# A change to a kernel

A Trainium2 kernel in Tile. Each change is traced through the code before it is run; then its result is given, and at the end why.

## The inputs

From the reference program:

~~~python
D_MODEL = 1024
BATCH = 1
SEQ = 1024
DEPTH = 1
CHUNK = 64
N_MEM = 256
GDN_HEAD_DIM = 128
GDN_WIDTH = D_MODEL
GDN_HEADS = GDN_WIDTH // GDN_HEAD_DIM
CONV_WIDTH = 4
GLA_HEADS = 4
GLA_KEY_WIDTH = D_MODEL // 2
GLA_VAL_WIDTH = D_MODEL
GLA_KEY_DIM = GLA_KEY_WIDTH // GLA_HEADS
GLA_VAL_DIM = GLA_VAL_WIDTH // GLA_HEADS
GLA_GATE_RANK = 16
GLA_GATE_TAU = 16.0
XATTN_HEADS = 4
XATTN_HEAD_DIM = D_MODEL // XATTN_HEADS
D_FF = 4 * D_MODEL
NORM_EPS = 1e-6
IN_SIZES = (GDN_WIDTH, GDN_WIDTH, GDN_WIDTH, GDN_WIDTH, GDN_HEADS, GDN_HEADS,
            GLA_KEY_WIDTH, GLA_KEY_WIDTH, GLA_VAL_WIDTH, GLA_VAL_WIDTH, GLA_GATE_RANK,
            D_MODEL, D_MODEL)
IN_WIDTH = 4 * GDN_WIDTH + 2 * GDN_HEADS + 2 * GLA_KEY_WIDTH + 2 * GLA_VAL_WIDTH + GLA_GATE_RANK + 2 * D_MODEL
kernel_name = "hybrid_gdn_gla_gated_merge_xattn_sqrelu"
_drawn_inputs = setup_inputs
def setup_inputs(seed: int = 0) -> dict:
    key = jax.random.key(seed)
    ks = iter(jax.random.split(key, 32))
    nrm = lambda shape, scale: jax.random.normal(next(ks), shape, jnp.float32) * scale
    gain = lambda n: 1.0 + nrm((DEPTH, n), 0.02)
    a_log = jnp.log(jax.random.uniform(next(ks), (DEPTH, GDN_HEADS), jnp.float32, 1.0, 16.0))
    dt = jnp.exp(jax.random.uniform(next(ks), (DEPTH, GDN_HEADS), jnp.float32, np.log(1e-3), np.log(1e-1)))
    dt_bias = dt + jnp.log(-jnp.expm1(-dt))
    return {
        "x": nrm((BATCH, SEQ, D_MODEL), 1.0),
        "mem": nrm((BATCH, N_MEM, D_MODEL), 1.0),
        "norm_mix_g": gain(D_MODEL),
        "w_in": nrm((DEPTH, D_MODEL, IN_WIDTH), D_MODEL ** -0.5),
        "gdn_conv_w": nrm((DEPTH, CONV_WIDTH, 3 * GDN_WIDTH), CONV_WIDTH ** -0.5),
        "gdn_a_log": a_log,
        "gdn_dt_bias": dt_bias,
        "gdn_norm_g": gain(GDN_HEAD_DIM),
        "gla_w_gate2": nrm((DEPTH, GLA_GATE_RANK, GLA_KEY_WIDTH), GLA_GATE_RANK ** -0.5),
        "gla_b_gate": nrm((DEPTH, GLA_KEY_WIDTH), 0.1),
        "gla_norm_g": gain(GLA_VAL_DIM),
        "w_branch_gdn": nrm((DEPTH, GDN_WIDTH, D_MODEL), GDN_WIDTH ** -0.5),
        "w_branch_gla": nrm((DEPTH, GLA_VAL_WIDTH, D_MODEL), GLA_VAL_WIDTH ** -0.5),
        "w_out": nrm((DEPTH, D_MODEL, D_MODEL), D_MODEL ** -0.5),
        "norm_xattn_g": gain(D_MODEL),
        "norm_mem_g": gain(D_MODEL),
        "xattn_wq": nrm((DEPTH, D_MODEL, D_MODEL), D_MODEL ** -0.5),
        "xattn_wk": nrm((DEPTH, D_MODEL, D_MODEL), D_MODEL ** -0.5),
        "xattn_wv": nrm((DEPTH, D_MODEL, D_MODEL), D_MODEL ** -0.5),
        "xattn_wo": nrm((DEPTH, D_MODEL, D_MODEL), D_MODEL ** -0.5),
        "norm_mlp_g": gain(D_MODEL),
        "mlp_w1": nrm((DEPTH, D_MODEL, D_FF), D_MODEL ** -0.5),
        "mlp_w2": nrm((DEPTH, D_FF, D_MODEL), D_FF ** -0.5),
        "norm_final_g": 1.0 + nrm((D_MODEL,), 0.02),
    }
def setup_inputs(seed=0):
    import zlib
    import numpy as np
    out = dict(_drawn_inputs(seed))
    spreads = {}
    factors = {'norm_mix_g': 3.325,
     'gdn_norm_g': 8.0,
     'gla_b_gate': 3.995,
     'gla_norm_g': 8.0,
     'norm_xattn_g': 8.0,
     'norm_mem_g': 8.0,
     'norm_mlp_g': 14.066,
     'norm_final_g': 8.426}
    for name, (base, spread) in spreads.items():
        noise = np.random.default_rng([zlib.crc32(name.encode()), seed]).standard_normal(out[name].shape)
        drawn = base * np.exp(spread * noise) if base else spread * noise
        out[name] = __import__('jax').numpy.asarray(drawn.astype(out[name].dtype))
    for name, factor in factors.items():
        out[name] = (out[name] * factor).astype(out[name].dtype)
    return out
~~~

## The kernel

This version passes the check below. Parts that the changes do not touch are left out, as marked.

~~~python
from collections import deque
from contextlib import ExitStack
import numpy as np
import concourse.bass as bass
import concourse.tile as tile
from concourse import mybir
from concourse.masks import make_identity
F32 = mybir.dt.float32
F32R = mybir.dt.float32r
AF = mybir.ActivationFunctionType
ALU = mybir.AluOpType
AX = mybir.AxisListType
MUL, ADD, SUB = ALU.mult, ALU.add, ALU.subtract
P = 128
D = 1024
T = 1024
NB = 8
MEM = 256
GH = 8
LH = 4
XH = 4
EPS = 1e-6
HALF = 512
NEG = -1.0e30
URGENT = 4000
NFILL = 5
EARLY = 2
def c3(t):
    return t.rearrange("p (c t) -> p c t", t=P)
def bcol(t, n):
    return t.rearrange("p (c t) -> p c t", t=1).broadcast_to([P, t.shape[1], n])
class Layer:
    def __init__(self, ctx, tc, a):
        self.ctx, self.tc, self.nc, self.a = ctx, tc, tc.nc, a
        self.n = 0
        self.dense = deque()
    def name(self, s):
        self.n += 1
        return f"{s}_{self.n}"
    def pool(self, ctx, name, side, bufs=1):
        return ctx.enter_context(self.tc.tile_pool(name=name, bufs=bufs, side=side, reuse_waits="tile"))
    def til(self, pool, shape, tag, dt=F32, bufs=None):
        kw = {} if bufs is None else {"bufs": bufs}
        return pool.tile(list(shape), dt, tag=tag, name=self.name(tag), **kw)
    def psd(self):
        return self.ps.tile([P, HALF], F32, tag="d", name=self.name("pd"), bufs=4)
    def pss(self):
        return self.ps.tile([P, HALF], F32, tag="s", name=self.name("ps"), bufs=4)
    def urgent(self):
        return self.tc.high_priority(offset=URGENT)
    def push(self, name, gen):
        self.dense.append((name, gen))
    def fill(self, n):
        while n > 0 and self.dense:
            try:
                next(self.dense[0][1])
                n -= 1
            except StopIteration:
                self.dense.popleft()
    def until(self, name):
        while any(k == name for k, _ in self.dense):
            self.fill(1)
    def drain(self):
        while self.dense:
            self.fill(1)
    def mm3(self, out, pairs):
        nc = self.nc
        n = len(pairs)
        for i, ((lh, ll), (rh, rl)) in enumerate(pairs):
            nc.tensor.matmul(out, lh, rh, start=(i == 0), stop=False)
            yield
            nc.tensor.matmul(out, lh, rl, start=False, stop=False)
            yield
            nc.tensor.matmul(out, ll, rh, start=False, stop=(i == n - 1))
            yield
    def all3(self, out, pairs):
        for _ in self.mm3(out, pairs):
            pass
    def pairs_fm(self, w, c0, act, half, m=P, ks=range(NB)):
        hi, lo = act[half]
        return [((w[0][:, k, c0:c0 + m], w[1][:, k, c0:c0 + m]), (hi[:, k, :], lo[:, k, :])) for k in ks]
    def pairs_tm(self, act, tb, w, ks=range(NB)):
        hi, lo = act[tb // 4]
        ts = slice((tb % 4) * P, (tb % 4 + 1) * P)
        return [((hi[:, k, ts], lo[:, k, ts]), (w[0][:, k, :], w[1][:, k, :])) for k in ks]
    def g_fm(self, getw, cols, act, evict, m=P):
        w = getw()
        for j, c0 in enumerate(cols):
            for half in range(2):
                pt = self.psd()
                yield from self.mm3(pt[:m], self.pairs_fm(w, c0, act, half, m))
                with self.urgent():
                    evict(j, half, pt)
    def rsqrt(self, pool, v, n):
        nc = self.nc
        y = self.til(pool, [P, 8], "rs_y", bufs=2)[:, :n]
        t = self.til(pool, [P, 8], "rs_t", bufs=2)[:, :n]
        o = self.til(pool, [P, 8], "rs_o", bufs=3)[:, :n]
        nc.gpsimd.tensor_tensor(y, v, self.mhalf[:, :n], ALU.pow)
        nc.vector.tensor_tensor(t, y, y, MUL)
        nc.vector.tensor_tensor(t, t, v, MUL)
        nc.vector.tensor_scalar(t, t, -0.5, 1.5, MUL, ADD)
        nc.vector.tensor_tensor(o, y, t, MUL)
        return o
    def split(self, raw, hi, lo, lo_eng=None):
        nc = self.nc
        nc.scalar.activation(hi, raw, AF.Copy)
        (lo_eng or nc.gpsimd).tensor_tensor(lo, raw, hi.bitcast(F32), SUB)
    def wunit(self, wp, src, shape, lo_eng=None, bufs=2, raws=3):
        nc = self.nc
        with self.urgent():
            hi = self.til(wp, [P] + shape, "whi", F32R, bufs=bufs)
            lo = self.til(wp, [P] + shape, "wlo", F32R, bufs=bufs)
            st = shape[0] // 2
            for i in range(2):
                s = (slice(None), slice(i * st, (i + 1) * st))
                raw = self.til(wp, [P, st] + shape[1:], "raw", bufs=raws)
                nc.sync.dma_start(raw, src[s])
                self.split(raw, hi[s], lo[s], lo_eng)
        return hi, lo
    def transpose4(self, srcs):
        pt = self.pss()
        for i, s in enumerate(srcs):
            self.nc.tensor.transpose(pt[:, i * P:(i + 1) * P], s, self.ident)
        return pt
    def slot(self, name, shape=(2, NB, HALF), dt=F32R):
        pool = self.bp if name[0] == "A" else self.bp2
        return self.til(pool, (P,) + shape, name, dt, bufs=1)
    def act(self, name):
        t = self.slot(name)
        return t[:, 0], t[:, 1]
    def colsum(self, out, src, n):
        for i in range(n):
            self.nc.tensor.matmul(out[:, i:i + 1], src[:, i * P:(i + 1) * P], self.ones, start=True, stop=True)
    def rms_cols(self, pool, acc, n, scale=1.0 / D):
        pt = self.pss()
        self.colsum(pt, acc, n)
        v = self.til(pool, [P, 16], "n_v", bufs=2)[:, :n]
        self.nc.vector.tensor_scalar(v, pt[:, :n], scale, EPS, MUL, ADD)
        return self.rsqrt(pool, v, n)
    def rows_of(self, r, n):
        pt = self.pss()
        for i in range(n):
            self.nc.tensor.matmul(pt[:, i * P:(i + 1) * P], r[:, i:i + 1].broadcast_to([P, P]), self.ident,
                                  start=True, stop=True)
        return pt
    def sumsq_add(self, pool, acc, blk, src, eng, tag, bufs):
        nc = self.nc
        if blk == 0:
            nc.scalar.activation(acc, src, AF.Square)
            return
        q = self.til(pool, [P, HALF], tag, bufs=bufs)[:, :src.shape[1]]
        nc.scalar.activation(q, src, AF.Square)
        eng.tensor_tensor(acc, acc, q, ADD)
    def scaled_split(self, pool, src, g, rb, hi, lo, lo_eng, tag, bufs):
        q = self.til(pool, [P, HALF], tag, bufs=bufs)
        self.nc.vector.scalar_tensor_tensor(q, src, g, rb, MUL, MUL)
        self.split(q, hi, lo, lo_eng)
    def consts(self):
        nc, a = self.nc, self.a
        cp = self.cp = self.pool(self.ctx, "const", "left")
        self.ident = self.til(cp, [P, P], "ident")
        make_identity(self.tc.nc, self.ident)
        self.mhalf = self.til(cp, [P, 16], "mhalf")
        nc.vector.memset(self.mhalf, -0.5)
        self.ones = self.til(cp, [P, 1], "ones")
        nc.vector.memset(self.ones, 1.0)
        cols = self.til(cp, [P, 56], "cols")
        nc.scalar.dma_start(cols, a["cols"])
        self.g_mix, self.g_x = cols[:, 0:8], cols[:, 8:16]
        self.g_mem, self.g_mlp = cols[:, 16:24], cols[:, 24:32]
        self.b_gate, self.g_fin = cols[:, 32:36], cols[:, 48:56]
        self.a_log, self.dt_bias = cols[:, 39:40], cols[:, 40:41]
        gh = self.til(cp, [P, 3], "ghalf")
        nc.vector.tensor_scalar(gh, cols[:, 36:39], 0.5, None, MUL)
        self.g_gdn, self.g_gla = gh[:, 0:1], gh[:, 1:3]
        self.convw = self.til(cp, [P, 24, 4], "convw")
        nc.scalar.dma_start(self.convw, a["convw"])
        self.tm = self.til(cp, [P, NB, 2, GH], "tm")
        self.geg = self.til(cp, [P, NB, GH], "geg")
        self.gneg = self.til(cp, [P, NB, GH], "gneg")
    def phase0(self, wp):
        nc, a = self.nc, self.a
        with ExitStack() as ctx:
            sp = self.pool(ctx, "p0", "right")
            mraw = self.til(sp, [P, NB, MEM], "mraw", bufs=1)
            mT = self.til(sp, [P, 2, NB, MEM], "mT", F32R, bufs=1)
            with self.urgent():
                for i in range(2):
                    nc.scalar.dma_start(mraw[:, 4 * i:4 * i + 4], a["memT"][:, 4 * i:4 * i + 4])
                for k in range(NB):
                    g = self.g_mem[:, k:k + 1]
                    nc.scalar.activation(mT[:, 0, k], mraw[:, k], AF.Copy, scale=g)
                    nc.vector.scalar_tensor_tensor(mT[:, 1, k], mraw[:, k], g, mT[:, 0, k].bitcast(F32), MUL, SUB)
            xs = []
            for half in range(2):
                x = self.til(sp, [P, NB, HALF], "x", bufs=2)
                for k in range(0, NB, 2):
                    nc.scalar.dma_start(x[:, k:k + 2], a["xT"][:, k:k + 2, half * HALF:(half + 1) * HALF])
                xs.append(x)
            def sums(src, w):
                acc = self.til(sp, [P, HALF], "acc", bufs=3)[:, :w]
                for k in range(NB):
                    self.sumsq_add(sp, acc, k, src[:, k], nc.vector if k % 2 else nc.gpsimd, "sq", 2)
                return acc
            kv, rm = {}, []
            def project(which, u):
                if u == 0:
                    kv[which] = self.til(sp, [P, 2, NB, MEM], "kv", F32R, bufs=1)
                dst = kv[which]
                w = self.wunit(wp, a[which][u], [NB, 256], nc.vector)
                for j in range(2):
                    pt = self.psd()
                    js = slice(j * P, (j + 1) * P)
                    yield from self.mm3(pt[:, :MEM], [((w[0][:, k, js], w[1][:, k, js]),
                                                       (mT[:, 0, k], mT[:, 1, k])) for k in range(NB)])
                    o = u * 2 + j
                    with self.urgent():
                        nc.scalar.activation(dst[:, 0, o, :], pt[:, :MEM], AF.Copy)
                        nc.vector.tensor_tensor(dst[:, 1, o, :], pt[:, :MEM], dst[:, 0, o, :].bitcast(F32), SUB)
            def fold_q(h):
                kT = kv["wk"]
                w = self.wunit(wp, a["wqT"][h], [2, 1024], nc.vector)
                for fb in range(0, NB, 2):
                    pt = self.psd()
                    for j in range(2):
                        fs = slice((fb + j) * P, (fb + j + 1) * P)
                        yield from self.mm3(pt[:, j * MEM:(j + 1) * MEM],
                                            [((w[0][:, k, fs], w[1][:, k, fs]),
                                              (kT[:, 0, 2 * h + k, :], kT[:, 1, 2 * h + k, :])) for k in range(2)])
                    with self.urgent():
                        st = self.til(sp, [P, 2, MEM], "gst", bufs=3)
                        for j in range(2):
                            nc.vector.tensor_tensor(st[:, j, :], pt[:, j * MEM:(j + 1) * MEM], rm[1], MUL)
                        nc.sync.dma_start(self.Gd[h][:, fb:fb + 2, :], st)
            def fold_o(h):
                vT = kv["wv"]
                w = self.wunit(wp, a["wo"][h], [2, 1024])
                for mb in range(2):
                    ms = slice(mb * P, (mb + 1) * P)
                    for half in range(2):
                        pt = self.psd()
                        s = slice(half * HALF, (half + 1) * HALF)
                        yield from self.mm3(pt, [((vT[:, 0, 2 * h + k, ms], vT[:, 1, 2 * h + k, ms]),
                                                  (w[0][:, k, s], w[1][:, k, s])) for k in range(2)])
                        with self.urgent():
                            st = self.til(sp, [P, 2, MEM], "gst", bufs=3)
                            nc.scalar.activation(st.rearrange("p a b -> p (a b)"), pt, AF.Copy, scale=rm[0][:, mb:mb + 1])
                            for j in range(2):
                                nc.sync.dma_start(self.Ud[half * 2 + j][:, 2 * h + mb, :], st[:, j, :])
            def x_norm(half, acc):
                r = self.rms_cols(sp, acc, 4)
                self.fill(16)
                rb = self.rows_of(r, 4)
                hi, lo = self.hT[half]
                for k in range(NB):
                    self.scaled_split(sp, xs[half][:, k], self.g_mix[:, k:k + 1], rb, hi[:, k], lo[:, k],
                                      nc.gpsimd if k % 2 else nc.vector, "sx", 2)
            for u in range(4):
                self.push(f"K{u}", project("wk", u))
            for h in range(XH):
                self.push(f"Q{h}", fold_q(h))
                if h == 1:
                    self.push_gate(wp, sp, 0, 2, "gst", 3, 3)
            for u in range(4):
                self.push(f"V{u}", project("wv", u))
                self.push(f"O{u}", fold_o(u))
                if u == 0:
                    self.push_gate(wp, sp, 2, 2, "gst", 3, 3)
            self.until("K0")
            macc = sums(mraw, MEM)
            self.until("K2")
            rm.append(self.rms_cols(sp, macc, 2))
            self.until("K3")
            pt = self.rows_of(rm[0], 2)
            rm.append(self.til(sp, [P, MEM], "rmb", bufs=1))
            nc.scalar.activation(rm[1], pt[:, :MEM], AF.Copy)
            acc = [sums(xs[i], HALF) for i in range(2)]
            self.until("Q0")
            x_norm(0, acc[0])
            self.until("Q1")
            x_norm(1, acc[1])
            self.drain()
    def log1p(self, e, w):
        nc = self.nc
        nc.scalar.activation(w, e, AF.Copy, bias=1.0)
        nc.vector.scalar_tensor_tensor(e, w, 1.0, e, SUB, SUB)
        nc.scalar.activation(w, w, AF.Ln)
        nc.vector.tensor_tensor(w, w, e, SUB)
    def g_small(self, wp, sp):
        nc = self.nc
        sm = self.sm = self.til(sp, [96, T], "sm", bufs=1)
        def evict(j, half, pt):
            nc.scalar.activation(sm[:, half * HALF:(half + 1) * HALF], pt[:96], AF.Copy)
        return self.g_fm(lambda: self.wunit(wp, self.a["w_small"], [NB, 96]), [0], self.hT, evict, m=96)
    def decay_rows(self, sp):
        nc, sm = self.nc, self.sm
# ... lines 298 to 302 left out
        nc.scalar.activation(e, e, AF.Exp, scale=-1.0)
        self.log1p(e, l)
        nc.vector.scalar_tensor_tensor(l, y, 0.0, l, ALU.max, ADD)
        na = self.til(sp, [P, 1], "na", bufs=1)[:8]
        nc.scalar.activation(na, self.a_log[:8], AF.Exp)
        nc.vector.tensor_scalar(l, l, na, -1.0, MUL, MUL)
        gb = self.til(sp, [P, T], "g1")[:64]
        nc.gpsimd.memset(gb, 0.0)
        nc.vector.tensor_tensor_scan(gb[0:8], self.mask[:8], l, 0.0, MUL, ADD)
        nc.scalar.dma_start(self.gcd, gb[0:8])
        nc.scalar.activation(gb[32:40], sm[32:40], AF.Tanh, scale=0.5)
        nc.vector.tensor_scalar(gb[32:40], gb[32:40], 0.5, 0.5, MUL, ADD)
        return gb
    def decay_cols(self, gb):
        nc = self.nc
        pt = self.pss()
        for c in range(NB):
            nc.tensor.transpose(pt[:, c * 64:(c + 1) * 64], gb[:, c * P:(c + 1) * P], self.ident[:64, :64])
        nc.vector.tensor_copy(self.tm, pt.rearrange("p (a b c) -> p a b c", b=2, c=32)[:, :, :, 0:GH])
        nc.scalar.activation(self.geg, self.tm[:, :, 0], AF.Exp)
        nc.vector.tensor_scalar(self.gneg, self.geg, -1.0, None, MUL)
    def push_gla_qk(self, wp, sp, h):
        nc = self.nc
        qk = [self.til(sp, [P, T], "qk", bufs=3) for _ in range(2)]
        def evict(j, half, pt):
            nc.scalar.activation(qk[j][:, half * HALF:(half + 1) * HALF], pt, AF.Copy,
                                 scale=(float(P) ** -0.5, 1.0)[j])
        self.push(f"qk{h}", self.g_fm(lambda: self.wunit(wp, self.a["w_gla"][3 * h], [NB, 256]),
                                      [0, P], self.hT, evict))
        return qk
    def push_gla_v(self, wp, sp, h):
        nc = self.nc
        v = self.til(sp, [P, NB, 256], "v", bufs=1)
        def gen():
            w = self.wunit(wp, self.a["w_gla"][3 * h + 1], [NB, 256])
            for g in range(4):
                pt = self.psd()
                for j in range(2):
                    yield from self.mm3(pt[:, j * 256:(j + 1) * 256], self.pairs_tm(self.hT, g * 2 + j, w))
                with self.urgent():
                    nc.scalar.activation(v[:, g * 2:g * 2 + 2, :], pt.rearrange("p (a b) -> p a b", a=2), AF.Copy)
        self.push(f"v{h}", gen())
        return v
    def push_gla_r(self, wp, sp, h):
        nc = self.nc
        sr = self.til(sp, [P, 2, T], "sr", bufs=1)
        def evict(j, half, pt):
            s = slice(half * HALF, (half + 1) * HALF)
            th = self.til(sp, [P, HALF], "th", bufs=1)
            nc.scalar.activation(th, pt, AF.Tanh, scale=0.5)
            nc.vector.scalar_tensor_tensor(sr[:, j, s], th, 1.0, pt, ADD, MUL)
        self.push(f"r{h}", self.g_fm(lambda: self.wunit(wp, self.a["w_gla"][3 * h + 2], [NB, 256]),
                                     [0, P], self.hT, evict))
        return sr
# ... lines 357 to 359 left out
        for half in range(2):
# ... lines 361 to 401 left out
    def gla_scores(self, sp, qd, kd, xc, kdec):
        nc = self.nc
        AT = self.til(sp, [P, NB, P], "AT", bufs=1)
# ... lines 405 to 424 left out
    def gla_scan(self, sp, AT, kdt, qdec, v, ge, nfill):
# ... lines 426 to 428 left out
        S = None
        for c in range(NB):
# ... lines 431 to 437 left out
            if c < NB - 1:
# ... lines 439 to 443 left out
                S = S2
            nc.vector.tensor_copy(o[:, c, :], po[:, :256])
            jk = self.til(sp, [P, 256], "jk", bufs=1)
            nc.scalar.activation(jk, o[:, c, :], AF.Square, scale=1.0 / 16.0, accum_out=ss[:, c:c + 1])
            self.fill(nfill)
        vv = self.til(sp, [P, NB], "vv", bufs=2)
        nc.vector.tensor_scalar(vv, ss, 1.0, EPS, MUL, ADD)
# ... lines 451 to 454 left out
        return o
    def gla_out(self, sp, h, o, sr):
        nc = self.nc
        for j in range(2):
            oT = self.til(sp, [P, T], "ex", bufs=4)
            for g in range(2):
                s = slice(g * HALF, (g + 1) * HALF)
                pt = self.transpose4([o[:, g * 4 + i, j * P:(j + 1) * P] for i in range(4)])
                nc.vector.scalar_tensor_tensor(oT[:, s], pt, self.g_gla[:, j:j + 1], sr[:, j, s], MUL, MUL)
            nc.scalar.dma_start(self.obd[2 * h + j], oT)
    def phase_gla(self, wp):
        nc = self.nc
        with ExitStack() as ctx:
            sp = self.pool(ctx, "pgla", "right", bufs=3)
            self.w2g = self.til(sp, [96, 512], "w2g", bufs=1)
            nc.scalar.dma_start(self.w2g, self.a["w2g"])
            self.mask = self.til(sp, [P, T], "mask", bufs=1)
            nc.gpsimd.memset(self.mask, 1.0)
            nc.gpsimd.memset(self.mask[:, 0:T:P], 0.0)
            self.push("small", self.g_small(wp, sp))
            qk = self.push_gla_qk(wp, sp, 0)
            self.until("small")
            self.fill(24)
            bc = self.gla_gate(sp, 0)
            gb = self.decay_rows(sp)
            self.until("qk0")
            for h in range(LH):
                prep = self.gla_prep(sp, qk, bc)
                v = self.push_gla_v(wp, sp, h)
                sr = self.push_gla_r(wp, sp, h)
                self.until(f"v{h}")
                if h == 0:
                    self.decay_cols(gb)
                self.fill(24)
                AT, kdt = self.gla_scores(sp, *prep[:3], qk[1])
                qdec, ge = qk[0], prep[3]
                self.until(f"r{h}")
                if h < LH - 1:
                    qk = self.push_gla_qk(wp, sp, h + 1)
                else:
                    self.push_gate(wp, sp, 2 * EARLY, 1, "th", 1, 3)
                o = self.gla_scan(sp, AT, kdt, qdec, v, ge, 3)
                if h < LH - 1:
                    self.until(f"qk{h + 1}")
                    bc = self.gla_gate(sp, h + 1)
                self.drain()
                self.gla_out(sp, h, o, sr)
    def push_conv(self, wp, sp, sq, name, blk, src, out):
        nc = self.nc
        def gen():
# ... lines 505 to 507 left out
            for half in range(2):
# ... lines 509 to 514 left out
                s = slice(half * HALF, (half + 1) * HALF)
                with self.urgent():
                    nc.scalar.activation(cin[:, 4 + half * HALF:4 + (half + 1) * HALF], pt, AF.Copy)
                    nc.scalar.activation(acc[:, s], pt, AF.Copy, scale=cw[:, 3:4])
# ... lines 519 to 521 left out
            for g in range(2):
                gs = slice(4 * g, 4 * g + 4)
                th = self.til(sq, [P, HALF], "tg", bufs=3)
                nc.scalar.activation(th, acc[:, g * HALF:(g + 1) * HALF], AF.Tanh, scale=0.5)
                nc.vector.scalar_tensor_tensor(o[:, gs], c3(th), 1.0, c3(acc)[:, gs], ADD, MUL)
        self.push(name, gen())
    def gdn_decay(self, sp, sq, h, st):
        nc = self.nc
        dm = st["dm"] = self.til(sp, [P, NB, P], "dm", bufs=2)
        nc.scalar.dma_start(dm.rearrange("p a b -> p (a b)"), self.gcd[h:h + 1, :].broadcast_to([P, T]))
        gl = self.til(sq, [P, NB], "gl", bufs=2)
        nc.vector.tensor_copy(gl, dm[:, :, 127])
        nc.gpsimd.affine_select(dm, dm, pattern=[[0, NB], [1, P]], compare_op=ALU.is_ge, fill=NEG,
                                base=0, channel_multiplier=-1)
        nc.vector.tensor_tensor(dm, dm, self.tm[:, :, 0, h:h + 1].broadcast_to([P, NB, P]), SUB)
        nc.scalar.activation(dm, dm, AF.Exp)
        ge = st["ge"] = self.til(sq, [P, NB], "gge", bufs=2)
        kf = st["kf"] = self.til(sq, [P, NB], "kf", bufs=2)
        nc.vector.tensor_tensor(kf, gl, self.tm[:, :, 0, h], SUB)
        nc.scalar.activation(kf, kf, AF.Exp)
        nc.scalar.activation(ge, gl, AF.Exp)
    def sumsq(self, sp, pt, ss):
        for i in range(4):
            jk = self.til(sp, [P, P], "jk", bufs=1)
            self.nc.scalar.activation(jk, pt[:, i * P:(i + 1) * P], AF.Square, accum_out=ss[:, i:i + 1])
    def gdn_keys(self, sp, sq, h, st):
        nc = self.nc
        k, dm = st["k"], st["dm"]
        kd = st["kd"] = self.til(sp, [P, NB, P], "kdt", bufs=2)
        ss = self.til(sq, [P, NB], "ssk", bufs=2)
# ... lines 552 to 566 left out
        NT = st["NT"] = self.til(sp, [P, NB, P], "NT", bufs=2)
# ... lines 568 to 576 left out
    def gdn_queries(self, sp, sq, st):
        nc = self.nc
        k, q, dm = st["k"], st["q"], st["dm"]
        AT = st["AT"] = self.til(sq, [P, NB, P], "AT", bufs=2)
# ... lines 581 to 593 left out
    def gdn_subst(self, sp, sq, sts):
        nc = self.nc
        C = self.til(sq, [P, 32, 32], "X", bufs=2)
        nc.gpsimd.memset(C[:, :, 16:32], 0.0)
        for e, st in enumerate(sts):
# ... lines 599 to 605 left out
        X = self.til(sq, [P, 32, 32], "X", bufs=2)
# ... lines 607 to 620 left out
        PT, PF = self.subPT, self.til(sp, [P, 16, P], "PF", bufs=1)
# ... lines 622 to 627 left out
    def gdn_inverse(self, sts, PF, nfill):
        nc = self.nc
        PT = self.subPT
# ... lines 631 to 637 left out
        for k in range(3):
            n, s = 96 - 32 * k, slice(32 + 32 * k, P)
            for NT, u, v in groups:
                pt = self.pss()
                for i in range(4):
                    Z = PT[:, v + i, s] if k == 0 else NT[:, u + i, s]
# ... lines 644 to 651 left out
    def gdn_v(self, sp, st):
        nc = self.nc
        v = st["v"] = self.til(sp, [P, NB, P], "v", bufs=2)
        for g in range(2):
            pt = self.transpose4([st["vT"][:, 4 * g + i, :] for i in range(4)])
            gs = slice(4 * g, 4 * g + 4)
            nc.vector.tensor_tensor(v[:, gs, :], c3(pt), bcol(st["vs"][:, gs], P), MUL)
    def gdn_scan(self, sp, hs, sts, nfill):
        nc = self.nc
        hs = list(zip(hs, sts))
        for h, st in hs:
# ... lines 663 to 707 left out
    def push_gdn_z(self, wp, sp, sq, h, st):
        nc = self.nc
        def evict(j, half, pt):
            if half == 0:
                st["sz"] = self.til(sq, [P, 32, 32], "X", bufs=2).rearrange("p a b -> p (a b)")
            s = slice(half * HALF, (half + 1) * HALF)
            th = self.til(sq, [P, HALF], "tg", bufs=3)
            nc.scalar.activation(th, pt, AF.Tanh, scale=0.5)
            nc.vector.scalar_tensor_tensor(st["sz"][:, s], th, 1.0, pt, ADD, MUL)
        self.push(f"z{h}", self.g_fm(lambda: self.wunit(wp, self.a["w_gdn"][4 * h + 3], [NB, P], raws=2),
                                     [0], self.hT, evict))
    def gdn_norm(self, sp, st):
        nc = self.nc
        v = st["v"]
        vv = self.til(sp, [P, NB], "vv", bufs=2)
        nc.vector.scalar_tensor_tensor(vv, st["ss"], 1.0 / P, st["eq"], MUL, ADD)
        f = self.rsqrt(sp, vv, NB)
        nc.vector.tensor_tensor(v, v, bcol(f, P), MUL)
    def gdn_out(self, h, st):
        nc = self.nc
        for g in range(2):
            s = slice(g * HALF, (g + 1) * HALF)
            pt = self.transpose4([st["v"][:, g * 4 + i, :] for i in range(4)])
            nc.vector.scalar_tensor_tensor(st["sz"][:, s], pt, self.g_gdn, st["sz"][:, s], MUL, MUL)
        nc.scalar.dma_start(self.oad[h], st["sz"])
    def push_gate(self, wp, sp, i, n=1, tag="tg", tbufs=3, raws=2):
        nc, a = self.nc, self.a
        src = a["w_gate2"][i // 2] if n == 2 else a["w_gate"][i - 2 * EARLY]
        def evict(j, half, pt):
            t = self.til(sp, [P, HALF], tag, bufs=tbufs)
            nc.scalar.activation(t, pt, AF.Tanh, scale=0.5)
            nc.scalar.dma_start(self.tgd[i + j][:, half * HALF:(half + 1) * HALF], t)
        self.push(f"g{i}", self.g_fm(lambda: self.wunit(wp, src, [NB, n * P], raws=raws), [j * P for j in range(n)],
                                     self.hT, evict))
    def phase_gdn(self, wp):
        nc, a = self.nc, self.a
        with ExitStack() as ctx:
            sp = self.pool(ctx, "pgdn", "right", bufs=2)
            sq = self.pool(ctx, "pgdn2", "right", bufs=2)
            self.subPT = self.til(sp, [P, 16, P], "subPT", bufs=1)
            nc.gpsimd.memset(self.subPT, 0.0)
            for tag in ("v", "X"):
                self.til(sq, [P, T], tag, bufs=2)
            def push_keys(hs):
                sts = [{}, {}]
                for h, st in zip(hs, sts):
                    st["k"] = self.til(sp, [P, NB, P], "k", bufs=4)
                    self.push_conv(wp, sp, sq, f"k{h}", GH + h, a["w_gdn"][4 * h], lambda acc, st=st: st["k"])
                return sts
# ... lines 757 to 761 left out
            for p in range(GH // 2):
# ... lines 763 to 767 left out
                    def out(acc, st=st):
                        st["vT"] = c3(acc)
                        return st["vT"]
# ... lines 771 to 790 left out
                PF = self.gdn_subst(sp, sq, sts)
# ... lines 792 to 801 left out
                if nxt:
                    for st, h in zip(nxt, (2 * p + 2, 2 * p + 3)):
                        self.gdn_decay(sp, sq, h, st)
                self.gdn_scan(sq, hs, sts, NFILL)
                last, sts = list(zip(hs, sts)), nxt
            self.push_gate(wp, sq, next(gates))
            self.fill(12)
            for h, st in last:
                self.gdn_norm(sq, st)
            self.fill(20)
            for h, st in last:
                self.gdn_out(h, st)
            self.drain()
    def load_T(self, pool, src, dst, ks=range(NB)):
        nc = self.nc
        for k in ks:
            for half in range(2):
                raw = self.til(pool, [P, HALF], "q", bufs=4)
                nc.scalar.dma_start(raw, src[k][:, half * HALF:(half + 1) * HALF])
                self.split(raw, dst[half][0][:, k, :], dst[half][1][:, k, :], nc.vector)
    def wslot(self, src, shape):
        nc, wp = self.nc, self.wp
        i = self.wn % 3
        self.wn += 1
        with self.urgent():
            hi = self.til(wp, [P] + shape, f"hi{i}", F32R, bufs=1)
            lo = self.til(wp, [P] + shape, f"lo{i}", F32R, bufs=1)
            st = shape[0] // 2
            for i in range(2):
                s = (slice(None), slice(i * st, (i + 1) * st))
                raw = self.til(wp, [P, st] + shape[1:], "raw", bufs=2)
                nc.sync.dma_start(raw, src[s])
                self.split(raw, hi[s], lo[s])
        return hi, lo
    def phase_merge(self, sp, obT):
        nc, a = self.nc, self.a
        oaT = [self.act("A0"), self.act("A1")]
        def load(src, tag, bufs):
            t = self.til(sp, [P, HALF], tag, bufs=bufs)
            nc.scalar.dma_start(t, src)
            return t
        def hs(half):
            return slice(half * HALF, (half + 1) * HALF)
        def g_yb(u):
            w = self.wslot(a["w_bgla"][u], [NB, 256])
            for j in range(2):
                blk = 2 * u + j
                for half in range(2):
                    tb = load(self.tgd[8 + blk][:, hs(half)], "acc", 2)
                    pt = self.psd()
                    yield from self.mm3(pt, self.pairs_fm(w, j * P, obT, half))
                    with self.urgent():
                        nc.vector.scalar_tensor_tensor(tb, tb, 1.0, pt, ADD, MUL)
                        nc.scalar.dma_start(self.m1d[blk][:, hs(half)], tb)
        mT = []
        def g_ya(u):
            w = self.wslot(a["w_bgdn"][u], [NB, 256])
            if u == 0:
                mT.extend([self.act("B0"), self.act("B1")])
            for j in range(2):
                blk = 2 * u + j
                for half in range(2):
                    ta = load(self.tgd[blk][:, hs(half)], "acc", 2)
                    m1 = load(self.m1d[blk][:, hs(half)], "e", 3)
                    pt = self.psd()
                    yield from self.mm3(pt, self.pairs_fm(w, j * P, oaT, half))
                    with self.urgent():
                        nc.vector.scalar_tensor_tensor(ta, ta, 1.0, pt, ADD, MUL)
                        nc.vector.tensor_tensor(m1, m1, ta, ADD)
                        self.split(m1, mT[half][0][:, blk, :], mT[half][1][:, blk, :],
                                   nc.vector if blk == NB - 1 else None)
        for u in range(4):
            self.push(f"yb{u}", g_yb(u))
# ... lines 875 to 880 left out
        return mT
    def push_halves(self, src, act, evict):
        ws = {}
        def gen(half, u):
            if half == 0 or u == 0:
                ws[u] = self.wslot(src[u], [NB, 256])
            for j in range(2):
                pt = self.psd()
                yield from self.mm3(pt, self.pairs_fm(ws[u], j * P, act, half))
                with self.urgent():
                    evict(2 * u + j, half, pt)
        for u in range(4):
            self.push(f"H0{u}", gen(0, u))
        for u in range(3, -1, -1):
            self.push(f"H1{u}", gen(1, u))
    def phase_out(self, sp, mT):
        nc, a = self.nc, self.a
        x1 = self.xT = self.slot("A0", (NB, T), F32)
        for half in range(2):
            s = slice(half * HALF, (half + 1) * HALF)
            for k in range(0, NB, 2):
                nc.scalar.dma_start(x1[:, k:k + 2, s], a["xT"][:, k:k + 2, s])
        h2 = self.h2 = {}
        self.acc = [self.til(sp, [P, HALF], "acc", bufs=2) for _ in range(2)]
        def evict(blk, half, pt):
            if half not in h2:
                h2[half] = self.act(("A1", "B0")[half])
            xb = x1[:, blk, half * HALF:(half + 1) * HALF]
            hi, lo = h2[half]
            g = self.g_x[:, blk:blk + 1]
            nc.vector.scalar_tensor_tensor(xb, pt, 0.5, xb, MUL, ADD)
            nc.scalar.activation(hi[:, blk], xb, AF.Copy, scale=g)
            nc.vector.scalar_tensor_tensor(lo[:, blk], xb, g, hi[:, blk].bitcast(F32), MUL, SUB)
            self.sumsq_add(sp, self.acc[half], blk if half == 0 else (blk + 2) % NB, xb, nc.gpsimd, "q", 4)
        self.push_halves(a["w_out"], mT, evict)
        self.drain()
    def phase_attn(self, sp):
# ... lines 918 to 921 left out
        def scales(half):
            r = self.rms_cols(sp, self.acc[half], 4)
            rs[half] = self.til(sp, [P, 2, 4], "rsc", bufs=2)
            for i, f in enumerate((sc, -sc)):
                nc.vector.tensor_scalar(rs[half][:, i], r, f, None, MUL)
        def flush():
            h, g, ps = pend.pop()
            if g not in pT:
                pT[g] = self.act(("B1", "A1")[g])
            for mb in range(2):
                pt = self.transpose4([e[:, mb * P:(mb + 1) * P] for e in ps])
                k = 2 * h + mb
                nc.scalar.activation(pT[g][0][:, k, :], pt, AF.Copy)
                nc.vector.tensor_tensor(pT[g][1][:, k, :], pt, pT[g][0][:, k, :].bitcast(F32), SUB)
# ... lines 936 to 965 left out
        self.acc = [self.til(sp, [P, HALF], "acc", bufs=2) for _ in range(2)]
        def evict(blk, half, pt):
            xb = x2[:, blk, half * HALF:(half + 1) * HALF]
            nc.vector.tensor_tensor(xb, pt, xb, ADD)
            self.sumsq_add(sp, self.acc[half], blk if half == 0 else (blk + 2) % NB, xb, nc.gpsimd, "q", 4)
# ... lines 971 to 978 left out
    def norm_mlp(self, sp, half, n):
        nc = self.nc
        r = self.rms_cols(sp, self.acc[half], 4)
        self.fill(n)
        rb = self.rows_of(r, 4)
        hi, lo = self.h3[half] = self.act(("B0", "B1")[half])
        for k in range(NB):
            self.scaled_split(sp, self.xT[:, k, half * HALF:(half + 1) * HALF], self.g_mlp[:, k:k + 1], rb,
                              hi[:, k], lo[:, k], nc.gpsimd if k % 2 else nc.vector, "q", 4)
    def phase_mlp(self, sp):
# ... lines 989 to 1007 left out
        def down(u, s, acc=None):
# ... lines 1009 to 1037 left out
        fin = self.slot("B0", (NB, T), F32)
# ... lines 1039 to 1047 left out
        self.drain()
        self.final(sp, fin, parts[-1], accs[-1])
    def final(self, sp, fin, s, acc):
        nc = self.nc
        n = s.stop - s.start
        r = self.rms_cols(sp, acc, n // P)
        self.fill(8)
        rb = self.rows_of(r, n // P)[:, :n]
        rs = self.til(sp, [P, HALF], "q", bufs=4)[:, :n]
        nc.scalar.activation(rs, rb, AF.Copy)
        dst = self.a["out"].rearrange("(k p) t -> p k t", p=P)
        for k in range(NB):
            g = self.g_fin[:, k:k + 1]
            o, x = fin[:, k, s], self.xT[:, k, s]
            if k % 4 == 3:
                nc.scalar.activation(o, x, AF.Copy, scale=g)
                nc.gpsimd.tensor_tensor(o, o, rs, MUL)
            else:
                nc.vector.scalar_tensor_tensor(o, x, g, rb, MUL, MUL)
            if k % 2:
                (nc.sync if k % 4 == 1 else nc.scalar).dma_start(dst[:, k - 1:k + 1, s], fin[:, k - 1:k + 1, s])
    def run(self):
        tc = self.tc
        self.ps = self.ctx.enter_context(tc.tile_pool(name="ps", bufs=4, space=bass.MemoryType.PSUM))
        dp = self.ctx.enter_context(tc.tile_pool(name="dram", bufs=1, space=bass.MemoryType.DRAM))
        dt = lambda shape, n: dp.tile(list(shape), F32, tag=n, name=n)
        self.Gd = [dt([P, NB, 256], f"Gd{h}") for h in range(XH)]
        self.Ud = [dt([P, NB, 256], f"Ud{h}") for h in range(4)]
        self.gcd = dt([GH, T], "gcd")
        self.obd = [dt([P, T], f"obd{k}") for k in range(NB)]
        self.oad = [dt([P, T], f"oad{k}") for k in range(NB)]
        self.tgd = [dt([P, T], f"tgd{k}") for k in range(16)]
        self.m1d = [dt([P, T], f"m1d{k}") for k in range(NB)]
        self.consts()
        self.bp = self.pool(self.ctx, "big", "left")
        self.hT = [self.act("A0"), self.act("A1")]
        with tc.manual_schedule(engines={mybir.EngineType.PE}):
            with ExitStack() as ctx:
                wp = self.pool(ctx, "w1", "left")
                self.phase0(wp)
                self.phase_gla(wp)
            with ExitStack() as ctx:
                wp = self.pool(ctx, "w2", "left")
                self.phase_gdn(wp)
                sp = self.pool(self.ctx, "plate", "right")
                self.bp2 = self.pool(self.ctx, "big2", "right")
                obT = [self.act("B0"), self.act("B1")]
                self.load_T(sp, self.obd, obT)
                for i in (14, 15):
                    self.push_gate(wp, sp, i, 1, "acc", 2)
                self.drain()
            self.wp, self.wn = self.pool(self.ctx, "w3", "left"), 0
            for i in (2, 1, 0):
                self.til(self.wp, [P, NB, 256], f"hi{i}", F32R, bufs=1)
                self.til(self.wp, [P, NB, 256], f"lo{i}", F32R, bufs=1)
            mT = self.phase_merge(sp, obT)
            self.phase_out(sp, mT)
            self.phase_attn(sp)
            self.phase_mlp(sp)
def _units(w, cols, n):
    w = w[:, cols]
    width = w.shape[1] // n
    return np.ascontiguousarray(w.reshape(8, P, n, width).transpose(2, 1, 0, 3))
def _rows(w, n):
    r, c = w.shape
    return np.ascontiguousarray(w.reshape(n, r // n // P, P, c).transpose(0, 2, 1, 3))
def _layout(i):
# ... lines 1115 to 1118 left out
    gq, gk, gv, gz, ga, gb, lq, lk, lv, lr, lg, ta, tb = [np.arange(off[j], off[j + 1]) for j in range(13)]
    A = {}
# ... lines 1121 to 1137 left out
    w2g = np.zeros((96, 512), w.dtype)
# ... lines 1139 to 1141 left out
    cols = np.zeros((P, 56), w.dtype)
# ... lines 1143 to 1164 left out
def kernel(**inputs):
# ... lines 1166 to 1169 left out
    for name, v in _layout(inputs).items():
        arrays[f"in_{name}_dram"] = v
        a[name] = nc.dram_tensor(f"in_{name}_dram", v.shape, mybir.dt.from_np(v.dtype), kind="ExternalInput").ap()
    a["out"] = nc.dram_tensor("out_0_dram", (D, T), F32, kind="ExternalOutput").ap()
# ... lines 1174 to 1179 left out
~~~

## The check

Each version is built for the chip and then run in the instruction-level simulator with its race detector on. The run must end, and the outputs must be finite and agree with the reference within bounds. A version can fail by a data race, a semaphore race, a deadlock, NaN or inf, wrong values, a read of memory that it has not written, or a refusal by the build. The simulator fills memory that was never written with NaN and refuses most reads of bytes that still belong to an earlier tile. Tile gives a tile its slot at its first write; tiles of one tag take their slots in the order in which the code first writes them, while other ready work may be reordered; a deadlock over slots is found when the kernel is built.

## Change 1, to the kernel above

~~~diff
--- before.py
+++ after.py
@@ -83,14 +83,15 @@
         hi, lo = act[tb // 4]
         ts = slice((tb % 4) * P, (tb % 4 + 1) * P)
         return [((hi[:, k, ts], lo[:, k, ts]), (w[0][:, k, :], w[1][:, k, :])) for k in ks]
-    def g_fm(self, getw, cols, act, evict, m=P):
+    def g_fm(self, getw, cols, act, evict, m=P, halves_first=False):
         w = getw()
-        for j, c0 in enumerate(cols):
-            for half in range(2):
-                pt = self.psd()
-                yield from self.mm3(pt[:m], self.pairs_fm(w, c0, act, half, m))
-                with self.urgent():
-                    evict(j, half, pt)
+        n = len(cols)
+        for i in range(2 * n):
+            j, half = (i % n, i // n) if halves_first else (i // 2, i % 2)
+            pt = self.psd()
+            yield from self.mm3(pt[:m], self.pairs_fm(w, cols[j], act, half, m))
+            with self.urgent():
+                evict(j, half, pt)
     def rsqrt(self, pool, v, n):
         nc = self.nc
         y = self.til(pool, [P, 8], "rs_y", bufs=2)[:, :n]
@@ -166,7 +167,8 @@
         self.ones = self.til(cp, [P, 1], "ones")
         nc.vector.memset(self.ones, 1.0)
         cols = self.til(cp, [P, 56], "cols")
-        nc.scalar.dma_start(cols, a["cols"])
+        with self.urgent():
+            nc.sync.dma_start(cols, a["cols"])
         self.g_mix, self.g_x = cols[:, 0:8], cols[:, 8:16]
         self.g_mem, self.g_mlp = cols[:, 16:24], cols[:, 24:32]
         self.b_gate, self.g_fin = cols[:, 32:36], cols[:, 48:56]
@@ -175,7 +177,7 @@
         nc.vector.tensor_scalar(gh, cols[:, 36:39], 0.5, None, MUL)
         self.g_gdn, self.g_gla = gh[:, 0:1], gh[:, 1:3]
         self.convw = self.til(cp, [P, 24, 4], "convw")
-        nc.scalar.dma_start(self.convw, a["convw"])
+        nc.sync.dma_start(self.convw, a["convw"])
         self.tm = self.til(cp, [P, NB, 2, GH], "tm")
         self.geg = self.til(cp, [P, NB, GH], "geg")
         self.gneg = self.til(cp, [P, NB, GH], "gneg")
@@ -187,7 +189,7 @@
             mT = self.til(sp, [P, 2, NB, MEM], "mT", F32R, bufs=1)
             with self.urgent():
                 for i in range(2):
-                    nc.scalar.dma_start(mraw[:, 4 * i:4 * i + 4], a["memT"][:, 4 * i:4 * i + 4])
+                    nc.sync.dma_start(mraw[:, 4 * i:4 * i + 4], a["memT"][:, 4 * i:4 * i + 4])
                 for k in range(NB):
                     g = self.g_mem[:, k:k + 1]
                     nc.scalar.activation(mT[:, 0, k], mraw[:, k], AF.Copy, scale=g)
@@ -196,7 +198,7 @@
             for half in range(2):
                 x = self.til(sp, [P, NB, HALF], "x", bufs=2)
                 for k in range(0, NB, 2):
-                    nc.scalar.dma_start(x[:, k:k + 2], a["xT"][:, k:k + 2, half * HALF:(half + 1) * HALF])
+                    nc.sync.dma_start(x[:, k:k + 2], a["xT"][:, k:k + 2, half * HALF:(half + 1) * HALF])
                 xs.append(x)
             def sums(src, w):
                 acc = self.til(sp, [P, HALF], "acc", bufs=3)[:, :w]
@@ -258,28 +260,29 @@
                                       nc.gpsimd if k % 2 else nc.vector, "sx", 2)
             for u in range(4):
                 self.push(f"K{u}", project("wk", u))
+                if u == 1:
+                    self.push_gate(wp, sp, 0, 2, "gst", 3, 3)
             for h in range(XH):
                 self.push(f"Q{h}", fold_q(h))
-                if h == 1:
-                    self.push_gate(wp, sp, 0, 2, "gst", 3, 3)
             for u in range(4):
                 self.push(f"V{u}", project("wv", u))
                 self.push(f"O{u}", fold_o(u))
-                if u == 0:
+                if u == 1:
                     self.push_gate(wp, sp, 2, 2, "gst", 3, 3)
+            acc = [sums(xs[i], HALF) for i in range(2)]
+            macc = sums(mraw, MEM)
             self.until("K0")
-            macc = sums(mraw, MEM)
+            self.fill(16)
+            x_norm(0, acc[0])
+            self.until("K1")
+            self.fill(40)
+            x_norm(1, acc[1])
+            self.until("g0")
+            rm.append(self.rms_cols(sp, macc, 2))
             self.until("K2")
-            rm.append(self.rms_cols(sp, macc, 2))
-            self.until("K3")
             pt = self.rows_of(rm[0], 2)
             rm.append(self.til(sp, [P, MEM], "rmb", bufs=1))
             nc.scalar.activation(rm[1], pt[:, :MEM], AF.Copy)
-            acc = [sums(xs[i], HALF) for i in range(2)]
-            self.until("Q0")
-            x_norm(0, acc[0])
-            self.until("Q1")
-            x_norm(1, acc[1])
             self.drain()
     def log1p(self, e, w):
         nc = self.nc
@@ -309,7 +312,7 @@
         gb = self.til(sp, [P, T], "g1")[:64]
         nc.gpsimd.memset(gb, 0.0)
         nc.vector.tensor_tensor_scan(gb[0:8], self.mask[:8], l, 0.0, MUL, ADD)
-        nc.scalar.dma_start(self.gcd, gb[0:8])
+        nc.sync.dma_start(self.gcd, gb[0:8])
         nc.scalar.activation(gb[32:40], sm[32:40], AF.Tanh, scale=0.5)
         nc.vector.tensor_scalar(gb[32:40], gb[32:40], 0.5, 0.5, MUL, ADD)
         return gb
@@ -461,13 +464,13 @@
                 s = slice(g * HALF, (g + 1) * HALF)
                 pt = self.transpose4([o[:, g * 4 + i, j * P:(j + 1) * P] for i in range(4)])
                 nc.vector.scalar_tensor_tensor(oT[:, s], pt, self.g_gla[:, j:j + 1], sr[:, j, s], MUL, MUL)
-            nc.scalar.dma_start(self.obd[2 * h + j], oT)
+            nc.sync.dma_start(self.obd[2 * h + j], oT)
     def phase_gla(self, wp):
         nc = self.nc
         with ExitStack() as ctx:
             sp = self.pool(ctx, "pgla", "right", bufs=3)
             self.w2g = self.til(sp, [96, 512], "w2g", bufs=1)
-            nc.scalar.dma_start(self.w2g, self.a["w2g"])
+            nc.sync.dma_start(self.w2g, self.a["w2g"])
             self.mask = self.til(sp, [P, T], "mask", bufs=1)
             nc.gpsimd.memset(self.mask, 1.0)
             nc.gpsimd.memset(self.mask[:, 0:T:P], 0.0)
@@ -528,7 +531,7 @@
     def gdn_decay(self, sp, sq, h, st):
         nc = self.nc
         dm = st["dm"] = self.til(sp, [P, NB, P], "dm", bufs=2)
-        nc.scalar.dma_start(dm.rearrange("p a b -> p (a b)"), self.gcd[h:h + 1, :].broadcast_to([P, T]))
+        nc.sync.dma_start(dm.rearrange("p a b -> p (a b)"), self.gcd[h:h + 1, :].broadcast_to([P, T]))
         gl = self.til(sq, [P, NB], "gl", bufs=2)
         nc.vector.tensor_copy(gl, dm[:, :, 127])
         nc.gpsimd.affine_select(dm, dm, pattern=[[0, NB], [1, P]], compare_op=ALU.is_ge, fill=NEG,
@@ -729,16 +732,16 @@
             s = slice(g * HALF, (g + 1) * HALF)
             pt = self.transpose4([st["v"][:, g * 4 + i, :] for i in range(4)])
             nc.vector.scalar_tensor_tensor(st["sz"][:, s], pt, self.g_gdn, st["sz"][:, s], MUL, MUL)
-        nc.scalar.dma_start(self.oad[h], st["sz"])
+        nc.sync.dma_start(self.oad[h], st["sz"])
     def push_gate(self, wp, sp, i, n=1, tag="tg", tbufs=3, raws=2):
         nc, a = self.nc, self.a
         src = a["w_gate2"][i // 2] if n == 2 else a["w_gate"][i - 2 * EARLY]
         def evict(j, half, pt):
             t = self.til(sp, [P, HALF], tag, bufs=tbufs)
             nc.scalar.activation(t, pt, AF.Tanh, scale=0.5)
-            nc.scalar.dma_start(self.tgd[i + j][:, half * HALF:(half + 1) * HALF], t)
+            nc.sync.dma_start(self.tgd[i + j][:, half * HALF:(half + 1) * HALF], t)
         self.push(f"g{i}", self.g_fm(lambda: self.wunit(wp, src, [NB, n * P], raws=raws), [j * P for j in range(n)],
-                                     self.hT, evict))
+                                     self.hT, evict, halves_first=n == 2))
     def phase_gdn(self, wp):
         nc, a = self.nc, self.a
         with ExitStack() as ctx:
@@ -817,7 +820,7 @@
         for k in ks:
             for half in range(2):
                 raw = self.til(pool, [P, HALF], "q", bufs=4)
-                nc.scalar.dma_start(raw, src[k][:, half * HALF:(half + 1) * HALF])
+                nc.sync.dma_start(raw, src[k][:, half * HALF:(half + 1) * HALF])
                 self.split(raw, dst[half][0][:, k, :], dst[half][1][:, k, :], nc.vector)
     def wslot(self, src, shape):
         nc, wp = self.nc, self.wp
@@ -838,7 +841,7 @@
         oaT = [self.act("A0"), self.act("A1")]
         def load(src, tag, bufs):
             t = self.til(sp, [P, HALF], tag, bufs=bufs)
-            nc.scalar.dma_start(t, src)
+            nc.sync.dma_start(t, src)
             return t
         def hs(half):
             return slice(half * HALF, (half + 1) * HALF)
@@ -852,7 +855,7 @@
                     yield from self.mm3(pt, self.pairs_fm(w, j * P, obT, half))
                     with self.urgent():
                         nc.vector.scalar_tensor_tensor(tb, tb, 1.0, pt, ADD, MUL)
-                        nc.scalar.dma_start(self.m1d[blk][:, hs(half)], tb)
+                        nc.sync.dma_start(self.m1d[blk][:, hs(half)], tb)
         mT = []
         def g_ya(u):
             w = self.wslot(a["w_bgdn"][u], [NB, 256])
@@ -899,7 +902,7 @@
         for half in range(2):
             s = slice(half * HALF, (half + 1) * HALF)
             for k in range(0, NB, 2):
-                nc.scalar.dma_start(x1[:, k:k + 2, s], a["xT"][:, k:k + 2, s])
+                nc.sync.dma_start(x1[:, k:k + 2, s], a["xT"][:, k:k + 2, s])
         h2 = self.h2 = {}
         self.acc = [self.til(sp, [P, HALF], "acc", bufs=2) for _ in range(2)]
         def evict(blk, half, pt):
@@ -1065,7 +1068,7 @@
             else:
                 nc.vector.scalar_tensor_tensor(o, x, g, rb, MUL, MUL)
             if k % 2:
-                (nc.sync if k % 4 == 1 else nc.scalar).dma_start(dst[:, k - 1:k + 1, s], fin[:, k - 1:k + 1, s])
+                nc.sync.dma_start(dst[:, k - 1:k + 1, s], fin[:, k - 1:k + 1, s])
     def run(self):
         tc = self.tc
         self.ps = self.ctx.enter_context(tc.tile_pool(name="ps", bufs=4, space=bass.MemoryType.PSUM))
~~~

### Trace

1. The diff, hunk by hunk.
- `g_fm`: one loop over 2n steps, with an optional half-major order; same "d" PSUM tag and same `evict(j, half, pt)`.
- `consts`: the `cols` load goes to the sync queue under `urgent()`; `convw` goes to the sync queue.
- `phase0` loads: `mraw` and the two `x` tiles are loaded from the sync queue.
- `phase0` order: gate pair g0 is pushed after K1, and g2 after O1. The `sums` calls move to the front. `x_norm(0)` follows K0 and `x_norm(1)` follows K1, with `fill(16)` and `fill(40)` in front of them. `rm` is built after g0 and K2.
- `gcd`, `obd`, `w2g`, `dm`, `oad`, `tgd`, `load_T`, `load`, `m1d`, `x1`, and the half of the output stores not yet on sync: the issuing engine changes from scalar to sync.
- `push_gate`: passes `halves_first=n == 2`.

2. `g_fm` index arithmetic. With n=2 and half-major order, i=0..3 gives (j,half) = (0,0), (1,0), (0,1), (1,1). Without the flag, `(i // 2, i % 2)` gives (0,0), (0,1), (1,0), (1,1), which is the old order. For n=1 the flag is false and i=0,1 gives (0,0), (0,1). Every pair is visited once, so this rewrite loses nothing. Each step takes 8 pairs times 3 matmuls, so it yields 24 times.

3. The DMAs on the sync queue. The moved copies are plain float32 copies with no cast and no accumulate, so they are legal on a hardware-generated queue. The Trainium skill's DMA page says that DMAs on one queue are not ordered by that queue and that completion needs the semaphore. Tile tracks each of these through its tiles, the DRAM tiles `gcd`, `obd`, `oad`, `tgd` and `m1d` included, and inserts the waits. Merging queues removes no dependency.

4. Tags in the moved part of `phase0`. The "acc" tag has 3 buffers, and three tiles are taken: `acc[0]`, `acc[1]`, `macc`. None waits for a release. "rs_o" has 3 buffers: r for half 0, r for half 1, then `rm[0]`. They fit although `rm[0]` lives to the last `fold_o`. "gst" holds `[P, HALF]` or `[P, 2, MEM]`, 2 KiB per partition in both forms. The evictions of g0 precede those of `fold_q`, and each tile is released by its store. No tag grows.

5. `rm` against its readers. `fold_q` reads `rm[1]` in its eviction. `self.until("g0")` overshoots by one matmul into K2, `rm[0]` is appended, `self.until("K2")` overshoots into K3, and then `rm[1]` is appended and written. Q0 begins only in `self.drain()`. These names exist before use.

6. Does any gate matmul run before its activations are written? This needs the counts. In `fill`, a `StopIteration` pops the generator and leaves n unchanged, so the call goes on into the next generator. A `project` unit yields 2 × 8 × 3 = 48 times.
- `until("K0")`: 48 calls consume K0. The 49th pops it and takes one step of K1. K1 stands at 1.
- `self.fill(16)`: K1 stands at 17.
- `x_norm(0, acc[0])`: after `rms_cols`, its own `self.fill(16)` takes K1 to 33. Then `rows_of` runs and `scaled_split` writes `hT[0]` for k=0..7.
- `until("K1")`: 15 calls take K1 to 48. The next pops it and takes one step of g0, which was pushed straight after K1. g0 stands at 1, on half 0. `hT[0]` has been written in program order, so this matmul is served.

7. Continuing with `self.fill(40)`: g0 stands at 41. Half 0 covers its first 48 yields, 24 for j=0 and 24 for j=1. Matmul 41 is in (1,0), so it still reads `hT[0]`. So far the order holds, with 7 matmuls of margin.

8. Then `x_norm(1, acc[1])` is entered. Its first line is `r = self.rms_cols(sp, acc, 4)`, its second is `self.fill(16)`, and only later come `rb = self.rows_of(r, 4)` and the loop with `hi, lo = self.hT[half]` that writes `hT[1]`. The inner `fill(16)` takes g0 from 41 to 57. Matmuls 42 to 48 finish half 0. Matmuls 49 to 57 belong to i=2, (j,half) = (0,1). These nine are k=0, 1 and 2 with three products each, and `pairs_fm` gives them `hi, lo = act[1]`, that is `hT[1]`.

9. Is `hT[1]` written anywhere earlier? It is created in `run` as `self.act("A1")` from the fresh pool `big`, and `act` only calls `til`; it writes nothing. The `phase0` loads write `mraw` and `x`, and the projections write `kv`. The only writer of `hT[1]` is the `scaled_split` loop of `x_norm(1)`, traced after those nine matmuls.

10. Could dependency tracking delay the matmuls until the write? Tile derives edges from accesses in traced order. A read traced before the write yields write-after-read, so the later split would wait for the read. TensorE is also under `manual_schedule`, and `rows_of`, which the split needs, is issued on TensorE after these matmuls. They cannot be moved behind it. The tile has not even received its slot, which comes at the first write. This is a read of never-written memory on every schedule.

11. Would the old order have met this? There g0 sat after Q1, and `until("Q1")` with its overshoot took one step of g0 before `x_norm(1)`. The old order of `g_fm` kept (0,0) for its first 24 yields, so the inner `fill(16)` ended at 17, all on `hT[0]`. Here 57 exceeds 48, so the margin is truly gone.

12. The other gate pair. g2 is pushed after O1 and runs only in `drain()`, after both halves are written. Later gates read `hT` after phase 0. No further fault there. The left-out bodies, such as `phase_gdn` and `gdn_scan`, are not judged.

13. Weighing. The queue moves, the tags and `rm` close. The certain fault is in step 8: nine matmuls of g0 read `hT[1]` before any write to it. The simulator fills such memory with NaN and reports the read, or the missing slot is reported first while building. The forecast is a read of unwritten memory, with a build refusal, a deadlock report or NaN as less likely faces of the same defect.

Verdict before the run: it reads memory that it has not written, or goes out of bounds (chance of passing: 4 in 100).

### Result

The version read memory that it had not written, or went out of bounds.

~~~text
RuntimeError: Attempt to read data for sbuf tensor A1_11_134 (id: 16) accessed memory that's uninitialized
~~~

## Why change 1 failed

Another version passed the same check. Against the failing version:

~~~diff
--- before.py
+++ after.py
@@ -275,7 +275,7 @@
             self.fill(16)
             x_norm(0, acc[0])
             self.until("K1")
-            self.fill(40)
+            self.fill(8)
             x_norm(1, acc[1])
             self.until("g0")
             rm.append(self.rms_cols(sp, macc, 2))
~~~

`A1_11_134` is `hT[1]`: `til` numbers its names through `name`, `consts` makes tiles 1 to 9, and `run` then makes "A0" the tenth and "A1" the eleventh. The only printed write of it is the `scaled_split` loop inside `x_norm(1, acc[1])`.

The failing order, counted in yields:
- Each K unit yields 48 times. `until("K1")` pops K1 and leaves g0 at 1, because g0 is now pushed after K1.
- `self.fill(40)` brings g0 to 41.
- Inside `x_norm(1)`, `self.fill(16)` runs before `rows_of` and the split loop, and brings g0 to 57.

With `halves_first`, yields 1 to 48 read `hT[0]` and yield 49 begins (0,1), which reads `hT[1]`. Matmuls 49 to 57, for k=0 to 2, therefore read it unwritten. A read traced before the write gets no edge to wait for it.

The hunk's `self.fill(8)` makes the counts 9 and then 25, so every matmul before the write stays within half 0. That cures the order. The rule that decides the case, that unwritten memory must as a rule not be read, is in the message; the counts are in the code.

A chip (not run) would be harmed: the TensorE page has each matmul stream its moving operand from SBUF, so leftover bytes would enter the sums that `evict` turns into gate values in `tgd[0]`.

The trace in hindsight. The forecast was right. Step 8 decided it: 41 plus 16 is 57, past the 48 yields of half 0. The recount of steps 6 to 8 agrees: K1 stands at 1, 17, 33 and 48, then g0 at 1, 41 and 57, and nine matmuls cross the boundary. Step 11 holds too: in the old order g0 stood at 17 of 24.

Step 13 left open whether "the missing slot is reported first while building". The result settles that: the simulator reported the read, so the build had let it through. Step 12 declined to judge left-out bodies, and nothing rests on them.

To carry over. When generator work is interleaved by yield counts and a consumer is moved ahead of its producer, sum every `fill` up to the producing write, including those inside the producing function, and compare with the first yield that reads the new data.
